# A change to a kernel

A Trainium2 kernel in raw Bass. Each change is traced through the code before it is run; then its result is given, and at the end why.

## The inputs

From the reference program:

~~~python
D_MODEL = 1024
BATCH = 1
SEQ = 256
DEPTH = 2
CHUNK = 64
N_A_LAYERS = DEPTH // 2
N_B_LAYERS = DEPTH - N_A_LAYERS
MIX_WIDTH = D_MODEL
MEM_TOKENS = 256
MEM_HEADS = 4
MEM_WIDTH = D_MODEL // 4
MEM_HEAD_DIM = MEM_WIDTH // MEM_HEADS
A_WIDTH = MIX_WIDTH - MEM_WIDTH
A_HEADS = 4
A_HEAD_DIM = A_WIDTH // A_HEADS
A_CONV = 4
B_HEAD_DIM = 64
B_HEADS = A_WIDTH // B_HEAD_DIM
B_WIDTH = B_HEADS * B_HEAD_DIM
BAND_CHUNKS = 9
BAND = BAND_CHUNKS * CHUNK
KV_PAD = BAND - CHUNK
MAX_REL = 128
REL_SIZE = MAX_REL + CHUNK
D_FF = ((8 * D_MODEL // 3 + 127) // 128) * 128
FFN_CONV = 3
A_IN = 4 * A_WIDTH + 2 * A_HEADS + MEM_WIDTH
B_IN = B_WIDTH + MEM_WIDTH
EPS = 1e-6
GRID_W = 64
CTX_LEN = 256
NA_HEADS = 8
NA_HEAD_DIM = 64
NA_WIDTH = NA_HEADS * NA_HEAD_DIM
NA_KH = 8
NA_KW = 16
HG_HEADS = 4
HG_KEY_DIM = 128
HG_VAL_DIM = 128
HG_KEY = HG_HEADS * HG_KEY_DIM
HG_VAL = HG_HEADS * HG_VAL_DIM
HG_CHUNK = 32
D_FF_2 = 2816
CONV_W = 3
N_EVEN = (DEPTH + 1) // 2
N_ODD = DEPTH // 2
def setup_inputs(seed=0):
    out = dict(first_inputs(seed))
    for name, value in second_inputs(seed + 1).items():
        if name != "x":
            out[name + "_2"] = value
    return out
def setup_inputs(seed=0):
    import zlib
    import numpy as np
    out = dict(_drawn_inputs(seed))
    spreads = {}
    factors = {'a_conv_b': 6.293,
     'ffn_conv_b': 3.687,
     'norm_mix_w_2': 4.556,
     'norm_ffn_w_2': 5.873,
     'na_rpb_2': 8.0,
     'hg_lb_logits_2': 8.0,
     'hg_norm_w_2': 8.0,
     'od_conv_b_2': 64.0,
     'ffn_conv_b_2': 8.0,
     'final_norm_w_2': 8.228}
    for name, (base, spread) in spreads.items():
        noise = np.random.default_rng([zlib.crc32(name.encode()), seed]).standard_normal(out[name].shape)
        drawn = base * np.exp(spread * noise) if base else spread * noise
        out[name] = __import__('jax').numpy.asarray(drawn.astype(out[name].dtype))
    for name, factor in factors.items():
        out[name] = (out[name] * factor).astype(out[name].dtype)
    return out
~~~

## The kernel

This version passes the check below. Parts that the changes do not touch are left out, as marked.

~~~python
import concourse.bass as bass
from concourse import mybir
from contextlib import ExitStack
FP = mybir.dt.float32
FR = mybir.dt.float32r
U32 = mybir.dt.uint32
ACT = mybir.ActivationFunctionType
ALU = mybir.AluOpType
AXX = mybir.AxisListType.X
P = 128
D = 1024
KB = D // P
T = 256
EPS = 1e-6
FF = 2816
NI = FF // 256
RING = 4
SLOTS = 3
TURN = 4
NEG = -1e30
MH, MD = 4, 192
BH = 12
HGH = 4
CH = 32
# ... lines 25 to 38 left out
COLUMN_BLOCKS = 2 * TURN
# ... lines 40 to 62 left out
        self.unit, self.kind, self.half, self.src = unit, kind, half, src
# ... lines 64 to 82 left out
JOBS, NU, LAST, ADA, SPLIT = plan()
# ... lines 84 to 119 left out
VECS = {}
# ... lines 121 to 127 left out
CONS = {}
# ... lines 129 to 134 left out
def build(nc, io, out):
    JN = JOBS
    with ExitStack() as ctx:
# ... lines 138 to 151 left out
        hd_hi = sb("hd_hi", [P, 2, T], FR)
        hd_lo = sb("hd_lo", [P, 2, T], FR)
# ... lines 154 to 158 left out
        ones = sb("ones", [P, P])
# ... lines 160 to 172 left out
        def area(at, *shape):
            n = 1
            for s in shape:
                n *= s
            assert at + n <= arena_floats, (at, n)
            a = arena[:, at:at + n]
            if len(shape) == 1:
                return a
            if len(shape) == 2:
                return a.rearrange("p (a b) -> p a b", b=shape[1])
            return a.rearrange("p (a b c) -> p a b c", b=shape[1], c=shape[2])
        def idle(at, *shape):
            a = t[:].rearrange("p k n -> p (k n)")[:, at:at + (shape[0] * shape[1] if len(shape) > 1 else shape[0])]
            return a.rearrange("p (a b) -> p a b", b=shape[1]) if len(shape) > 1 else a
        g_row = idle(0, 6, T)
# ... lines 188 to 197 left out
        av = area(5120, 2, 768)
        ao = area(6656, 6, T)
        qm = area(8192, 2, T)
        m_arg = area(8704, 384)
        m_e = area(9088, 384)
# ... lines 203 to 209 stand in the diff
        a_p = [area(8704 + 256 * i, 256) for i in range(4)]
# ... lines 211 to 217 stand in the diff
        f_g = area(10240, 2, T)
        f_a = area(10752, 2, T)
        xt = area(4096, 2, D)
        gate_wide = area(6144, D)
        final_rows = area(7168, D)
# ... lines 223 to 256 left out
        def vc(name, c=0, n=1):
            at = VECS[name][0] + c
            return vec[:, at:at + n]
        def cn(name):
            if name in HCONS:
                return idle(*HCONS[name])
            at, w = CONS[name]
            return con[:, at:at + w]
        def psum(name):
            return ctx.enter_context(nc.psum_tensor(name, [P, 512], FP))
        L = [psum("L0"), psum("L1")]
        Dn = [psum(f"D{i}") for i in range(4)]
        M0 = psum("M0")
        N0 = psum("N0")
        ident = cn("ident")
# ... lines 272 to 274 left out
        def chunk_sum(n):
            b, at = ((Dn[1], P), (Dn[2], 0), (Dn[3], 0), (M0, T))[n % 4]
            return b[:, at + n // 4 * P:at + n // 4 * P + P]
        def tile(h, qb, q, k, w, v, mix, bufs, bias=None, needs=None):
            pr = (h % 2) * 64
            return dict(w=w, pr=pr, qb=qb, mix=mix + h // 2, bias=bias, v=v, p=bufs[0], needs=needs,
                        t=bufs[1], q=q[pr:pr + 64, h // 2, qb * P:qb * P + P], k=k(slice(pr, pr + 64), h // 2, w))
        def rpb_and_zeros(n):
            at = arena[:, 10752 + 64 * n:10752 + 64 * n + T]
            return bass.AP(tensor=at.tensor, offset=at.offset, ap=[list(at.ap[0]), [3584 - 64 * n, 2], [1, T]])
# ... lines 285 to 291 left out
        T_B = memory_tiles(1, bqm, (b_p, b_t), "b_qm") + \
            [tile(h, qb, bq, lambda p, c, w: bk[p, c, 0:w], P * (qb + 1),
                  [bv[:, kb, h * 64:h * 64 + 64] for kb in range(qb + 1)], 0, (b_p, b_t),
                  band[:, h, P * qb:P * qb + P * (qb + 1)].unsqueeze(1), f"b_q{h // 4}")
# ... lines 296 to 302 left out
        FB = {0: [L[0], L[1], Dn[2], Dn[3]], 1: [N0, Dn[1], L[0], L[1]], 2: [L[0], L[1], N0, L[0]]}
        def ffn_bank(i, r):
            return FB[i if isinstance(i, int) and i < 2 else 2][r]
        NARROW = ([Dn[0], Dn[1]], [Dn[2][:, 0:T], Dn[2][:, T:512]], [N0[:, 0:T], Dn[3][:, 0:T]])
        WIDE = ([Dn[0], Dn[1], M0], [Dn[2][:], Dn[3][:]], [N0[:, 0:T]])
        ld = {n: sem(f"ld_{n}") for n in ("x", "vec", "con", "gate", "ctx", "band", "nbias", "hcons", "finw", "crow")}
        raw_full = [sem(f"raw_full{i}") for i in range(RING)]
        ld_mem = [sem(f"ld_mem{i}") for i in range(4)]
        ld_first = [sem(f"ld_first{i}") for i in range(3)]
        raw_used = [sem(f"raw_used{i}") for i in range(RING)]
        unit_hi = sem("unit_hi")
        job_done, job_evac = sem("job_done"), sem("job_evac")
# ... lines 315 to 321 stand in the diff
            "ml_post", "ml_rv", "ml_rs", "ml_h", "mix_hi_done", "mix_lo_done", "ffn_half", "ffn_low", "ffn_free", "ffn_y", "ffn_g", "ffn_tap", "ffn_h", "ffn_act", "hdh_done", "hdl_done", "down_done",
            "at_sc", "at_max", "at_exp", "at_nrm", "at_tp", "at_pt", "at_o", "hgf_sig", "hgq_silu",
            "c_row_ready", "xt_turned", "xt_copied", "gate_turned", "gate_copied", "fin_sq", "fin_rv", "fin_rs", "lb_in", "lb_exp", "hg_fg", "hg_g", "hg_b", "hg_bd", "hg_e", "hg_kd", "hg_att", "hg_kdt",
            "hg_am", "hg_u", "hg_st", "hg_o", "hg_sq", "hg_rv", "hg_rs", "hg_sc", "hg_tr", "hg_h", "od_h")}
        MIX = {"memA": 2, "ml": 4, "memB": 6, "B": 12, "hg": 16, "na": 20, "od": 24}
        N_FINAL = 5
# ... lines 328 to 342 left out
        def _(sp):
            for i in range(4):
                c = slice(512 * i, 512 * i + 512)
# ... lines 346 to 354 left out
            with sp.Fori(1, whole) as g:
                for r in range(RING):
                    sp.wait_ge(raw_used[r], g)
                    sp.dma_start(raw[r][:], io["units"][bass.ds(RING * g + r, 1)].rearrange("a p n -> (a p) n")) \
# ... lines 359 to 362 left out
            for n in range(4):
                c = slice(512 * (n % 2), 512 * (n % 2) + 512)
                sp.wait_ge(R["t_done"], KB * N_FINAL + n + 1)
# ... lines 366 to 368 left out
        def _(gp):
            def add_squares(stat_number):
                two, done = sq[:, 0:2, :], SIX.index(stat_number)
                for i in (1, 2):
                    gp.wait_ge(R["sq_done"], 4 * stat_number + i + 1)
                    if i == 2:
                        gp.wait_ge(R["sq_pair"], 2 * done + 1)
                    nc.gpsimd.tensor_tensor(two, two, sq[:, 2 * i:2 * i + 2, :], ALU.add).then_inc(R["sq_pair"], 1)
                gp.wait_ge(R["sq_pair"], 2 * done + 2)
# ... lines 378 to 383 stand in the diff
                gp.wait_ge(R["ml_e"], h + 1)
                for c in (0, T):
                    nc.gpsimd.tensor_tensor(m_e[:, c:c + P], m_e[:, c:c + P], cn("causal"), ALU.mult) \
                        .then_inc(R["ml_mask"], 1)
            gp.wait_ge(R["ml_s"], MH)
            gp.dma_start(t[:], io["ctx"]).then_inc(ld["ctx"], 16)
            add_squares(2)
            gp.wait_ge(R["rs_done"], 4)
# ... lines 392 to 403 left out
        def _(act):
# ... lines 405 to 411 left out
            def rows_out():
                name, j = MODS[copied[0]]
                if copied[0] % 4 == 3:
                    act.wait_ge(*used(j.unit))
                    if copied[0] > 3:
                        act.wait_ge(R["ada_turned"], copied[0] // 4)
                    A.activation(ada_row[:], m_rows, ACT.Copy).then_inc(R["ada_out"], 1)
# ... lines 419 to 432 left out
            def square(src, i):
                A.activation(sq[:, 2 * i:2 * i + 2, :], src[:, 2 * i:2 * i + 2, :], ACT.Square) \
                    .then_inc(R["sq_done"], 1)
            def root(dst=rs[:]):
                stats[0] += 1
                act.wait_ge(R["rv_done"], stats[0])
                A.activation(dst, var[:], ACT.Sqrt).then_inc(R["rs_done"], 1)
# ... lines 440 to 444 left out
            def apply(shift=None, col=0, before=None):
# ... lines 446 to 449 left out
                for k in range(KB):
                    act.wait_ge(R["t_done"], base + k + 1)
# ... lines 452 to 513 left out
            def ffn(name, f, func, token_rows=False, each_block=None):
                j0, at = JOBS[name][0].number, VECS["ffn_conv"][0] + 8 * NI * f
# ... lines 516 to 611 left out
            for i in range(4):
                b2, c = slice(2 * i, 2 * i + 2), slice(512 * i, 512 * i + 512)
                act.wait_ge(ld_mem[i], 16)
                A.activation(h_hi[:, b2, T:512], t[:, b2, :], ACT.Copy).then_inc(R["ctx_hi"], 1)
# ... lines 616 to 619 left out
                A.activation(whi[0][:, c], raw[0][:, c], ACT.Copy).then_inc(R["piece_hi"] if i < 3 else unit_hi, 1)
# ... lines 621 to 632 left out
            def o_sig(n, j):
                dst = ao[:, 2 * n:2 * n + 2, :]
                A.activation(dst, dst, ACT.Sigmoid).then_inc(R["o_sig"], 1)
            def first_silu():
                act.wait_ge(ld["vec"], 16)
                act.wait_ge(R["sc_clear"], 1)
                A.activation(sc[:, :, 6:8], vc("cc", 0, 16).rearrange("p (k n) -> p k n", n=2), ACT.Silu) \
                    .then_inc(R["cc_ready"], 1)
# ... lines 641 to 644 left out
            def forget_logs():
                act.wait_ge(R["gate_in"], 1)
                A.activation(g_row[0:4, 2, :], g_row[0:4, 2, :], ACT.Exp).then_inc(R["gate_e"], 1)
                act.wait_ge(R["gate_e"], 1)
                A.activation(g_row[0:4, 2, :], g_row[0:4, 2, :], ACT.Ln, bias=1.0).then_inc(R["gate_l"], 1)
            attention(T_A, 0, 0, NARROW, BESIDE_A,
                      {JOBS["a_qk0"][0]: first_silu, JOBS["a_qk1"][0]: lambda: q_silu(1, None)}, {6: forget_logs})
            def a_keys(n, j):
                q_silu(n + 2, j)
                if n == 1:
                    upto(JOBS["a_qk"][2].unit + 2)
                    act.wait_ge(R["row_ready"], 1)
                    A.activation(g_row[0:4, 5, :], g_row[0:4, 5, :], ACT.Exp, scale=-1.0).then_inc(R["em_exp"], 1)
# ... lines 658 to 664 left out
            for h in range(MH + 1):
                if h < MH:
# ... lines 667 to 671 left out
                    upto(JOBS["a_o"][2].unit)
                    output_gate(1)
                if h:
                    _, _, pr = pieces(h - 1)
                    act.wait_ge(R["ml_num"], h)
# ... lines 677 to 683 stand in the diff
                if h == 2:
                    output_gate(2)
                if h == 3:
# ... lines 687 to 693 stand in the diff
                    .then_inc(R["mix_hi_done"], 1)
            upto(JOBS["a_out"][0].unit)
            act.wait_ge(ld["ctx"], 16)
            for i in range(4):
                square(t, i)
            jobs("mv1")
            root(rs2)
            def a_rows(n, j):
                square(x, n)
                rows_hi(lambda k: vc("ffn_g", k), n)
# ... lines 704 to 707 left out
            for i in range(4):
                act.wait_ge(R["x_ready"], i + 1)
                square(x, i)
                rows_hi(lambda k: vc("kv_g", k), i)
            for i in range(4):
                rows_hi(lambda k: vc("mix_g", KB + k), i, T)
# ... lines 714 to 719 left out
            def ctx_hi(k, b):
                act.wait_ge(R["ctx_t"], k + 1)
                shift = mod[:].rearrange("p a b c -> p (a b c)")[:, bass.ds(2 * k + 1, 1)]
                A.activation(h_all[:, bass.ds(k, 1), 2 * T:3 * T], ctx_t[b % 2].unsqueeze(1), ACT.Identity, bias=shift) \
# ... lines 724 to 727 left out
            def b_rows(n, j):
                square(x, n)
                rows_hi(lambda k: vc("ffn_g", KB + k), n)
# ... lines 731 to 734 left out
            ffn("ffn1", 1, ACT.Silu, each_block=ctx_hi)
            for i in range(4):
                act.wait_ge(R["x_ready"], 4 + i + 1)
                square(x, i)
                for c in (2 * i, 2 * i + 1):
                    A.activation(sg[:, c, :], x[:, c, :], ACT.Square, scale=vc("fin_g", c)).then_inc(R["sg_done"], 1)
# ... lines 741 to 746 left out
            A.activation(rs2, v1, ACT.Sqrt, scale=EPS).then_inc(R["rs1_done"], 1)
# ... lines 748 to 751 left out
            def of(name, half=0):
                act.wait_ge(job_evac, JOBS[name][half].banked + 1)
# ... lines 754 to 757 left out
            def turned_keys(e):
                act.wait_ge(R["hg_att"], e + 1)
                A.activation(s_kt.rearrange("p a b -> p (a b)"), Dn[1][:], ACT.Copy).then_inc(R["hg_kdt"], 1)
            for e in range(2 * HGH + 3):
# ... lines 762 to 772 left out
                if e < 2 * HGH:
# ... lines 774 to 777 left out
                    A.activation(s_k[s], s_b[s][:, 0:T], ACT.Exp, scale=-1.0).then_inc(R["hg_e"], 1)
# ... lines 779 to 802 left out
                if e >= 2 and e % 2 == 0 and e <= 2 * HGH:
                    h = e // 2 - 1
                    act.wait_ge(R["hg_o"], e)
                    A.activation(hf[1][:, h, 0:T], N0[:, 0:T], ACT.Copy).then_inc(R["hg_sq"], 1)
# ... lines 807 to 810 left out
                if e >= 3 and e % 2 == 1:
                    h = (e - 3) // 2
                    act.wait_ge(R["hg_rv"], h + 1)
                    A.activation(h_rs[:, h, :], h_rs[:, h, :], ACT.Sqrt).then_inc(R["hg_rs"], 1)
# ... lines 815 to 863 left out
            def row_root(tb):
                act.wait_ge(R["fin_rv"], tb + 1)
                A.activation(h_rs[:, tb, 0:1], h_rs[:, tb, 0:1], ACT.Sqrt).then_inc(R["fin_rs"], 1)
# ... lines 867 to 874 left out
        def _(dve):
            V = nc.vector
            steps, made, stats, applied, rounded = [0], [0], [0], [0], [0]
            def step(ins):
                ins.then_inc(dve_step, 1)
                steps[0] = steps[0] + 1
            def sync():
                dve.wait_ge(dve_step, steps[0])
# ... lines 883 to 902 left out
            def pair(ap):
                return ap.rearrange("p (a b) -> p a b", b=T)
            def stat(dim=D):
                dve.wait_ge(R["ss_done"], stats[0] + 1)
# ... lines 907 to 909 left out
                V.reciprocal(var[:], var[:]).then_inc(R["rv_done"], 1)
            def apply(g, src=None, dst=None, shift=None, col=0, before=None, to_h=True):
                src = x if src is None else src
                dst = t if dst is None else dst
                dve.wait_ge(R["rs_done"], stats[0])
                if before:
                    dve.wait_ge(job_done, before)
                for k in range(KB):
                    V.scalar_tensor_tensor(dst[:, k, :], src[:, k, :], g(k), rs[:], ALU.mult, ALU.mult) \
                        .then_inc(R["t_done"], 1)
                if to_h:
                    for q in range(KB):
                        dve.wait_ge(R["h_hi_done"], rounded[0] + q + 1)
                        a, b = h_lo[:, q, col // T, :], h_hi[:, q, col:col + T].bitcast(FP)
                        if shift is None:
                            V.tensor_tensor(a, t[:, q, :], b, ALU.subtract).then_inc(R["h_lo_done"], 1)
# ... lines 926 to 931 left out
            def rows_lo(g, i, col=0):
                for c in (2 * i, 2 * i + 1):
                    dve.wait_ge(R["h_hi_done"], rounded[0] + c + 1)
                    V.scalar_tensor_tensor(h_lo[:, c, col // T, :], x[:, c, :], g(c), h_hi[:, c, col:col + T].bitcast(FP),
                                           ALU.mult, ALU.subtract).then_inc(R["h_lo_done"], 1)
# ... lines 937 to 953 left out
            def attention(tl, t0, g0, mixbase, banks, beside={}, evac=None, after={}):
# ... lines 955 to 957 left out
                for s in range(pairs + 2):
# ... lines 959 to 994 left out
                    if 0 <= s - 2 < pairs and s % 2:
# ... lines 996 to 998 left out
                        V.tensor_tensor(mix_lo[:, m, :], OB[(g0 + gg) % len(OB)], mix_hi[:, m, :].bitcast(FP),
                                        ALU.subtract).then_inc(R["mix_lo_done"], 1)
# ... lines 1001 to 1015 left out
            def ffn(name, f, offsets, gate=None, scaled=True, g=None, early=None, rows=None, looped=None, each_block=None):
                unit, each = ffn_unit(name)
                d0 = SPLIT[JOBS[name][0].unit]
                at = VECS["ffn_conv"][0] + 8 * NI * f
# ... lines 1020 to 1037 left out
                def keep_columns(turn):
# ... lines 1039 to 1042 left out
                    at = turn * (2 * TURN) + 2 * COLUMN_BLOCKS * f
# ... lines 1044 to 1090 left out
                def hidden(i, h_=hd_hi[:], l_=hd_lo[:]):
                    dve.wait_ge(R["hdh_done"], i + (f * NI + 1))
                    V.tensor_tensor(l_, f_h, h_.bitcast(FP), ALU.subtract).then_inc(R["hdl_done"], 1)
                upto(unit(1, -1))
                if not scaled:
                    stat()
                    dve.wait_ge(R["rs_done"], stats[0])
# ... lines 1098 to 1143 left out
                for n in range(4):
# ... lines 1145 to 1159 left out
                    else:
                        for c in range(2):
                            dst = x[:, 2 * n + c, :]
                            ins = V.scalar_tensor_tensor(dst, Dn[n][:, c * T:c * T + T], gate(2 * n + c), dst,
# ... lines 1164 to 1173 left out
            for i in range(4):
                b2, c = slice(2 * i, 2 * i + 2), slice(512 * i, 512 * i + 512)
                dve.wait_ge(R["ctx_hi"], i + 1)
                V.tensor_tensor(h_lo[:, b2, 1, :], t[:, b2, :], h_hi[:, b2, T:512].bitcast(FP), ALU.subtract) \
                    .then_inc(R["ctx_lo"], 1)
                if i < 3:
                    dve.wait_ge(R["piece_hi"], i + 1)
                else:
                    dve.wait_ge(unit_hi, 1)
                V.tensor_tensor(wlo[0][:, c], raw[0][:, c], whi[0][:, c].bitcast(FP), ALU.subtract) \
                    .then_inc(R["piece_lo"] if i < 3 else raw_used[0], 1)
            made[0] = 1
            V.memset(m_rows, 0.0).then_inc(R["rows_clear"], 1)
# ... lines 1187 to 1192 left out
            apply(lambda k: vc("mix_g", k))
            jobs("mv0", to_mkv(0, 1))
            def qk_conv(n, j, b):
                if n >= 2:
                    dve.wait_ge(R["q_silu"], n - 1)
                at = VECS["a_conv"][0] + 10 * n
                return conv(m_y[n % 2], pair(b[:]),
                            [(lambda c, o=o: vec[:, at + 5 * c + o:at + 5 * c + o + 1]) for o in range(4)],
                            lambda c: vec[:, at + 5 * c + 4:at + 5 * c + 5], (0, 1, 2, 3))
            g4 = [g_row[0:4, i, :] for i in range(6)]
# ... lines 1203 to 1210 stand in the diff
                step(V.tensor_tensor(g_row[0:4, 0:2, :], M0[0:4, :].rearrange("p (a b) -> p a b", b=T), bias, ALU.add))
                sync()
                V.scalar_tensor_tensor(g4[2], g4[1], -1.0, g4[1], ALU.mult, ALU.min).then_inc(R["gate_in"], 1)
                step(V.tensor_scalar(g4[1], g4[1], 0.0, None, ALU.min))
            def gate_scans():
                dve.wait_ge(R["gate_l"], 1)
                sync()
                step(V.tensor_tensor(g4[1], g4[1], g4[2], ALU.subtract))
                sync()
                step(V.tensor_tensor_scan(g4[3], ones[0:4, 0:1].to_broadcast([4, T]), g4[1], 0.0, ALU.mult, ALU.add))
                sync()
                step(V.tensor_tensor(g4[0], g4[0], g4[3], ALU.subtract))
                sync()
                step(V.tensor_tensor_scan(g4[4], g4[0], g4[0], 0.0, ALU.max, ALU.max))
                sync()
                step(V.tensor_tensor(g4[5], g4[3], g4[4], ALU.add))
                sync()
                V.tensor_scalar(g4[4], g4[4], -1.0, None, ALU.mult).then_inc(R["row_ready"], 1)
            def gate_columns():
                dve.wait_ge(R["acol_T"], 1)
# ... lines 1231 to 1241 stand in the diff
            jobs("a_qk", lambda n, j, b: qk_conv(n + 2, j, b), {2: gate_columns}, rest_behind=(3,))
            def output_gate(n):
                j = JOBS["a_o"][n]
                dve.wait_ge(job_done, j.number + 1)
                V.tensor_copy(ao[:, 2 * n:2 * n + 2, :], pair(bank(j)[:])).then_inc(job_evac, 1)
            upto(JOBS["a_o"][2].unit)
            output_gate(0)
            def weight_logs(h):
                dve.wait_ge(R["ml_s"], h + 1)
                step(V.tensor_copy(m_em[h % 2], Dn[1][:, T:512]))
                step(V.tensor_scalar(m_arg[:, 0:T], Dn[1][:, 0:T], g_col[:, 0, h:h + 1], 0.0, ALU.add, ALU.min))
                V.tensor_scalar(m_arg[:, T:T + P], Dn[1][:, P:T], g_col[:, 1, h:h + 1], 0.0, ALU.add, ALU.min) \
                    .then_inc(R["ml_arg"], 1)
            def weigh(h):
                dve.wait_ge(R["ml_mask"], 2 * h + 2)
                V.scalar_tensor_tensor(m_p, Dn[0][:, 0:384], MD ** -0.5, m_e, ALU.mult, ALU.mult) \
# ... lines 1258 to 1285 stand in the diff
            output_gate(1)
            for h in range(MH):
                if h + 1 < MH:
                    weight_logs(h + 1)
                numerator(h)
                if h + 1 < MH:
# ... lines 1292 to 1298 left out
            dve.wait_ge(R["ml_rs"], 1)
            for h in range(MH):
                full, half, pr = pieces(h)
                hp = slice(pr, pr + 64)
                V.tensor_tensor(m_hm[:, full, :], ao[:, full, :], m_v[:, h, :], ALU.mult).then_inc(R["ml_h"], 1)
                V.tensor_tensor(m_hm[hp, half, :], ao[hp, half, :], m_v[hp, h, :], ALU.mult).then_inc(R["ml_h"], 1)
            for i in range(2):
                b3 = slice(3 * i, 3 * i + 3)
                dve.wait_ge(R["ml_h"], 4 * i + 4)
                dve.wait_ge(R["mix_hi_done"], MIX["memA"] + i + 1)
                V.tensor_tensor(mix_lo[:, b3, :], m_hm[:, b3, :], mix_hi[:, b3, :].bitcast(FP), ALU.subtract) \
                    .then_inc(R["mix_lo_done"], 1)
            def modulation(layer, c0, c1, ready, gains, fin=None):
                at = c0 if layer or c0 < 16 else c0 - 16
                dve.wait_ge(R["ada_turned"], (at + c1 - c0) // 8)
                bias = vc("ada_b", 48 * layer + c0, c1 - c0).unsqueeze(2).to_broadcast([P, c1 - c0, 2])
                step(V.tensor_tensor(mod[:, layer, c0:c1, :], m_cols[:, at:at + c1 - c0, :], bias, ALU.add))
                sync()
                for slot, blk, c, name, at in gains:
                    step(V.scalar_tensor_tensor(gain[:, slot, :], mod[:, layer, blk:blk + KB, c], 1.0,
                                                vc(name, at, KB), ALU.add, ALU.mult))
                sync()
                if fin is not None:
                    step(V.tensor_tensor(gain[:, fin, :], gain[:, fin, :], vc("fin_g", 0, KB), ALU.mult))
                    sync()
                V.tensor_copy(mod_mark[:], ones[:, 0:1]).then_inc(R["mod_ready"], 1)
# ... lines 1325 to 1329 left out
            residual("a_out", g=lambda k: vc("ffn_g", k))
            dve.wait_ge(R["c_row_ready"], 1)
            ffn("ffn0", 0, CAUSAL3, scaled=False, g=lambda k: vc("kv_g", k))
            for i in range(4):
                rows_lo(lambda k: vc("mix_g", KB + k), i, T)
            upto(JOBS["kv_v0"][0].unit)
            stat()
            dve.wait_ge(R["rs_done"], stats[0])
            def store_k(n):
                return lambda b: V.tensor_tensor(bk[:, 2 * n:2 * n + 2, :], pair(b[:]), over_rows(rs[:]), ALU.mult)
            def store_v(n):
                def run(b):
                    step(V.tensor_scalar(bv[:, 0, 256 * n:256 * n + 256], b[:, 0:T], rs_col[:, 0:1], None, ALU.mult))
                    return V.tensor_scalar(bv[:, 1, 256 * n:256 * n + 256], b[:, T:512], rs_col[:, 1:2], None, ALU.mult)
# ... lines 1344 to 1352 left out
            stores = {}
# ... lines 1354 to 1362 left out
            V.tensor_tensor(lb[:, 1], lg[:, 1], lb[:, 2], ALU.subtract).then_inc(R["lb_in"], 1)
# ... lines 1364 to 1389 left out
            dve.wait_ge(R["ss_done"], stats[0] + 1)
# ... lines 1391 to 1395 left out
            V.reciprocal(var[:], var[:]).then_inc(R["rv_done"], 1)
# ... lines 1397 to 1474 left out
            def store(j):
                dve.wait_ge(job_done, j.number + 1)
                b = bank(j)[:]
                V.tensor_copy(homes[j], b if j.kind == "fm2" else pair(b)).then_inc(job_evac, 1)
            def store_nq(n):
                j = JOBS["e_nq"][n]
                dve.wait_ge(job_done, j.number + 1)
                V.tensor_scalar(nq[:, 2 * n:2 * n + 2, :], pair(bank(j)[:]), 0.125, None, ALU.mult).then_inc(job_evac, 1)
# ... lines 1483 to 1485 left out
            for n, j in enumerate(JOBS["e_hi0"]):
                dve.wait_ge(job_done, j.number + 1)
                V.tensor_copy(hv[:, 2 * n:2 * n + 2, 0:256], pair(bank(j)[:])).then_inc(job_evac, 1)
# ... lines 1489 to 1492 left out
            for i in range(1, passes + 4):
# ... lines 1494 to 1508 left out
                if i >= 5 and i % 2 == 1:
                    h = (i - 5) // 2
                    dve.wait_ge(R["mix_hi_done"], MIX["B"] + h + 1)
                    V.tensor_tensor(mix_lo[:, 4 + h, :], hf[0][:, h, T:512], mix_hi[:, 4 + h, :].bitcast(FP),
                                    ALU.subtract).then_inc(R["mix_lo_done"], 1)
# ... lines 1514 to 1541 left out
            def noise_columns():
# ... lines 1543 to 1546 left out
                V.tensor_copy(mod_mark[:], ones[:, 0:1]).then_inc(R["mod_ready"], 1)
# ... lines 1548 to 1561 left out
            V.memset(m_rows, 0.0).then_inc(R["rows_clear"], 1)
# ... lines 1563 to 1574 left out
            def short_conv(n):
                dve.wait_ge(job_evac, JOBS["o_cu"][2 * n + 1].banked + 1)
                at = VECS["od_conv"][0] + 8 * n
# ... lines 1578 to 1583 left out
            def short_lo(n):
                dve.wait_ge(R["mix_hi_done"], MIX["na"] + n + 1)
                V.tensor_tensor(mix_lo[:, 2 * n:2 * n + 2, :], ocv, mix_hi[:, 2 * n:2 * n + 2, :].bitcast(FP),
                                ALU.subtract).then_inc(R["mix_lo_done"], 1)
# ... lines 1588 to 1614 left out
            def row_scale(n):
                c = slice(512 * (n % 2), 512 * (n % 2) + 512)
                dve.wait_ge(R["fin_rs"], n // 2 + 1)
                V.scalar_tensor_tensor(t_rows[:, n // 2, c], xt[:, n // 2, c], h_rs[:, n // 2, 0:1], final_rows[:, c],
                                       ALU.mult, ALU.mult).then_inc(R["t_done"], 1)
# ... lines 1620 to 1633 left out
        def _(pe):
            mm = nc.tensor.matmul
# ... lines 1636 to 1644 left out
            def job(j, first=False, h_base=None, mixed=None, parts=(0, 1), order=range(KB), mid=None, begin=True, end=True,
# ... lines 1646 to 1656 left out
                def product(part, k, start, stop, terms=((0, 0), (0, 1), (1, 0))):
# ... lines 1658 to 1665 left out
                    else:
                        dst = b[:, part * 256:part * 256 + 256]
                        at = (c0 if j.kind == "tm" else j.half * T) + part * P
# ... lines 1669 to 1709 left out
            def turn(n):
                pe.wait_ge(R["ada_out"], n + 1)
                for c in range(2):
                    ins = mm(m_cols[:, 8 * n + c:8 * n + 8:2, :], ada_row[:, c * P:c * P + P], cn("fold"), start=True, stop=True)
                ins.then_inc(R["ada_turned"], 1)
# ... lines 1715 to 1725 left out
            def sums(i):
                pe.wait_ge(R["sq_done"], 4 * stats[0] + i + 1)
                for k in (2 * i, 2 * i + 1):
                    ins = mm(N0[:, 0:T], ones[:, 0:P], sq[:, k, :], start=k == 0, stop=k == KB - 1)
                if i == 3:
                    ins.then_inc(R["ss_done"], 1)
# ... lines 1732 to 1735 left out
            def last_sums():
# ... lines 1737 to 1740 left out
                pe.wait_ge(R["sq_six"], SIX.index(stats[0]) + 1)
                mm(N0[:, 0:T], ones[:, 0:P], sq[:, 0, :], start=True, stop=False)
                pe.wait_ge(R["sq_done"], 4 * stats[0] + 4)
                for k in (6, 7):
                    ins = mm(N0[:, 0:T], ones[:, 0:P], sq[:, k, :], start=False, stop=k == 7)
                ins.then_inc(R["ss_done"], 1)
# ... lines 1747 to 1802 left out
            def boundary_sums(i):
                pe.wait_ge(R["sq_done"], 4 * stats[0] + i + 1)
# ... lines 1805 to 1809 left out
                if i == 3:
                    ins.then_inc(R["ss_done"], 1)
                    stats[0] += 1
            def x_turns():
                for n in range(4):
                    at = (n // 2) * P
# ... lines 1816 to 1826 left out
            def ffn(name, f, mid=None, behind=sums, token_rows=False, then=None):
# ... lines 1828 to 1869 left out
                def chunk(unit_used, slot, i, which):
                    pe.wait_ge(*unit_used)
                    w = weights(slot)
                    for part in range(2):
                        r = 2 * which + part
                        if isinstance(i, int) and i == 1 and part == 0 and which == 0:
                            pe.wait_ge(R["rv_done"], stats[0])
# ... lines 1877 to 1886 left out
                def down(unit_used, slot, i, first=False):
# ... lines 1888 to 1890 left out
                    if token_rows:
                        for kt in range(2):
                            for n in range(4):
                                at, c = (n // 2) * P, 512 * (n % 2)
# ... lines 1895 to 1905 left out
                def last_down():
# ... lines 1907 to 1911 left out
                    if token_rows:
                        for n in range(4):
                            at, c = (n // 2) * P, 512 * (n % 2)
# ... lines 1915 to 1957 left out
            def first_ready(k):
                pe.wait_ge(R["ctx_lo"], k // 2 + 1)
                if k < 6:
                    pe.wait_ge(R["piece_lo"], k // 2 + 1)
# ... lines 1962 to 1964 left out
            pe.wait_ge(R["ones_set"], 1)
            stat()
            jobs("mv0")
            def gate_products():
                pe.wait_ge(ld["gate"], 16)
                pe.wait_ge(R["rows_clear"], 1)
                for i in range(2):
                    for g in range(4):
                        ins = mm(m_rows[32 * g:32 * g + 8, :], gw[:, 2 * g + i, :], t[:, 2 * g + i, :],
                                 start=i == 0, stop=i == 1)
                ins.then_inc(R["gate_parts"], 1)
            def gate_fold():
                pe.wait_ge(R["gate_copy"], 1)
                for which in range(2):
                    ins = mm(M0[0:4, which * T:which * T + T], cn("fold")[:, 4 * which:4 * which + 4], ada_row[:],
# ... lines 1980 to 1986 left out
            for tb in range(2):
                ins = nc.tensor.transpose(M0[:, 4 * tb:4 * tb + 4], g_row[0:4, 0, tb * P:tb * P + P],
                                          ident[0:4, 0:4])
            ins.then_inc(R["acol_T"], 1)
            job(JOBS["a_o"][0])
# ... lines 1992 to 2000 stand in the diff
                       start=True, stop=False)
                    ins = mm(Dn[0][:, c:c + w], ak[hp, half, sb_ * P:sb_ * P + P], aq[hp, half, q0:T],
                             start=False, stop=True)
                ins.then_inc(R["ml_s"], 1)
            def weighted(dst, lhs):
                mm(dst, lhs(0), m_p[:, 0:T], start=True, stop=False)
                return mm(dst[:, P:T], lhs(1), m_p[:, T:T + P], start=False, stop=True)
            pe.wait_ge(R["em_ready"], 1)
            pe.wait_ge(R["q_silu"], 6)
            pe.wait_ge(R["cc_ready"], 1)
            pe.wait_ge(R["rows_clear"], 2)
# ... lines 2012 to 2014 left out
            for h in range(MH):
                full, half, pr = pieces(h)
                hp = slice(pr, pr + 64)
                pe.wait_ge(R["ml_p"], h + 1)
                if h + 1 < MH:
                    scores(h + 1)
# ... lines 2021 to 2036 stand in the diff
            jobs("mk1")
            turn(1)
            jobs("mv1")
            pe.wait_ge(R["ml_post"], MH)
            stat()
# ... lines 2042 to 2045 left out
            pe.wait_ge(R["rs_done"], stats[0])
            for tb in range(2):
                ins = mm(Dn[2][:, tb:tb + 1], rs[0:1, tb * P:tb * P + P], ones[0:1, 0:1], start=True, stop=True)
# ... lines 2049 to 2055 left out
            def split_entry(ja, jb):
# ... lines 2057 to 2059 left out
                def still(half, k):
                    return [q[:, k, half * P:half * P + P] for q in w]
# ... lines 2062 to 2070 left out
                for k in range(KB):
                    pe.wait_ge(R["h_hi_done"], h_in[0] + k + 1)
                    for half, dst, c1 in ((0, ba[:, 0:T], T), (1, bb[:], 512)):
                        for which in range(2):
                            mm(dst, still(half, k)[which], moving(k, 0, c1)[0], start=half == 1 and k == 0 and which == 0,
                               stop=False, skip_group_check=True)
                for k in range(KB):
                    pe.wait_ge(R["h_lo_done"], h_in[0] + k + 1)
                    ins = mm(ba[:, 0:T], still(0, k)[0], moving(k, 0, T)[1], start=False, stop=k == KB - 1,
# ... lines 2080 to 2082 left out
                    ins = mm(bb[:], still(1, k)[0], moving(k, 0, 512)[1], start=False, stop=k == KB - 1,
# ... lines 2084 to 2098 left out
            for e in range(2 * HGH):
# ... lines 2100 to 2112 left out
                if e == 0:
                    pe.wait_ge(R["ada_out"], 3)
# ... lines 2115 to 2134 left out
                for tb in range(2):
                    for c in range(4):
                        at = (4 * tb + c) * CH
# ... lines 2138 to 2152 left out
            pe.wait_ge(R["rows_clear"], 3)
# ... lines 2154 to 2206 left out
    by_name.update(b_q2=np.stack([bw[2], bo[0], bo[1]]))
# ... lines 2208 to 2288 left out
~~~

## The check

Each version is built for the chip and then run in the instruction-level simulator with its race detector on. The run must end, and the outputs must be finite and agree with the reference within bounds. A version can fail by a data race, a semaphore race, a deadlock, NaN or inf, wrong values, a read of memory that it has not written, or a refusal by the build. The simulator fills memory that was never written with NaN and refuses most reads of bytes that still belong to an earlier tile.

## Change 1, to the kernel above

~~~diff
--- before.py
+++ after.py
@@ -203,7 +203,7 @@
         m_p = area(9472, 384)
         m_em = [area(9856, T), area(10112, T)]
         m_d = area(10368, T)
-        m_d2 = area(10624, T)
+        m_sum = area(10624, T)
         m_sq = area(10880, 2, T)
         m_v = area(11392, MH, T)
         m_y = [m_sq, area(11392, 2, T)]
@@ -211,7 +211,12 @@
         a_t = area(9728, 2, 256)
         m_hm = aq
         g_col = area(12432, 2, 4)
-        m_sel = area(12440, 4, P)
+        v_one = area(12440, 2, MH * P)
+        rows_two = hd_hi[:].rearrange("p a b -> p (a b)")
+        pick = hd_lo[:].rearrange("p a b -> p (a b)").rearrange("p (h n) -> p h n", n=P)
+        def v_halves(n):
+            at = v_one[:, :, n * P:n * P + P]
+            return bass.AP(tensor=at.tensor, offset=at.offset, ap=[list(at.ap[0]), [MH * P, 2], [P + 64, 2], [1, 64]])
         f_y = area(8704, 2, T)
         f_s = area(9216, 2, T)
         f_h = area(9728, 2, T)
@@ -315,7 +320,7 @@
         out_done = sem("out_done")
         dve_step, act_step = sem("dve_step"), sem("act_step")
         R = {n: sem(n) for n in (
-            "ones_set", "sc_clear", "cc_ready", "rows_clear", "ada_out", "ada_turned", "ctx_hi", "ctx_lo", "piece_hi", "piece_lo", "sq_done", "sq_pair", "sq_six", "ss_done", "rv_done", "rs_done", "t_done",
+            "ones_set", "sc_clear", "pick_clear", "ml_fold", "cc_ready", "rows_clear", "ada_out", "ada_turned", "ctx_hi", "ctx_lo", "piece_hi", "piece_lo", "sq_done", "sq_pair", "sq_six", "ss_done", "rv_done", "rs_done", "t_done",
             "h_hi_done", "h_lo_done", "rs_turn", "ctx_t", "sg_done", "v1_done", "rs1_done", "x_ready", "mod_ready", "q_silu", "o_sig",
             "gate_parts", "gate_copy", "gate_T", "gate_in", "gate_e", "gate_l", "row_ready", "em_exp", "em_ready",
             "acol_T", "acol_ready", "ml_s", "ml_arg", "ml_e", "ml_mask", "ml_p", "ml_num", "ml_sq", "ml_ss",
@@ -378,6 +383,8 @@
                 nc.gpsimd.tensor_tensor(sq[:, 0, :], sq[:, 0, :], sq[:, 1, :], ALU.add).then_inc(R["sq_six"], 1)
             nc.gpsimd.memset(ones[:], 1.0).then_inc(R["ones_set"], 1)
             nc.gpsimd.memset(sc[:], 0.0).then_inc(R["sc_clear"], 1)
+            nc.gpsimd.memset(hd_hi[:].bitcast(FP), 0.0).then_inc(R["pick_clear"], 1)
+            nc.gpsimd.memset(hd_lo[:].bitcast(FP), 0.0).then_inc(R["pick_clear"], 1)
             gp.wait_ge(ld["con"], 16)
             gp.dma_start(c_row, io["crow"]).then_inc(ld["crow"], 16)
             for h in range(MH):
@@ -677,7 +684,7 @@
                     if h > 1:
                         act.wait_ge(R["ml_ss"], h - 1)
                     A.activation(m_sq[:, 0, :], Dn[2][:, 0:T], ACT.Square).then_inc(R["ml_sq"], 1)
-                    A.activation(m_sq[pr:pr + 64, 1, :], Dn[2][pr:pr + 64, T:512], ACT.Square) \
+                    A.activation(m_sq[pr:pr + 64, 1, :], Dn[3][pr:pr + 64, 0:T], ACT.Square) \
                         .then_inc(R["ml_sq"], 1)
                     rows_out()
                     rows_out()
@@ -687,7 +694,7 @@
                     upto(JOBS["mk1"][0].unit)
             upto(JOBS["mv1"][0].unit)
             act.wait_ge(R["ml_rv"], MH)
-            A.activation(m_v, m_v, ACT.Sqrt).then_inc(R["ml_rs"], 1)
+            A.activation(m_v, m_v, ACT.Sqrt, scale=float(MD)).then_inc(R["ml_rs"], 1)
             for i in range(2):
                 act.wait_ge(R["ml_h"], 4 * i + 4)
                 A.activation(mix_hi[:, 3 * i:3 * i + 3, :], m_hm[:, 3 * i:3 * i + 3, :], ACT.Copy) \
@@ -1203,8 +1210,9 @@
             def gate_copy():
                 dve.wait_ge(R["gate_parts"], 1)
                 V.tensor_copy(ada_row[:], m_rows).then_inc(R["gate_copy"], 1)
-                for h in range(MH):
-                    step(V.tensor_copy(m_sel[0:4, h, :], ident[0:4, h:h + 1].to_broadcast([4, P])))
+                dve.wait_ge(R["pick_clear"], 2)
+                for at in (0, 32):
+                    step(V.tensor_copy(pick[at:at + 4], ident[at:at + 4, at:at + 4].unsqueeze(2).to_broadcast([4, MH, P])))
             def gate_rows():
                 dve.wait_ge(R["gate_T"], 1)
                 bias = vc("gate_b", 0, 2)[0:4].unsqueeze(2).to_broadcast([4, 2, T])
@@ -1231,11 +1239,23 @@
                 step(V.tensor_copy(g_col.rearrange("p a b -> p (a b)"), M0[:, 0:8]))
                 dve.wait_ge(R["em_exp"], 1)
                 sync()
-                V.tensor_scalar(g4[5], g4[5], 1e18, None, ALU.min).then_inc(R["em_ready"], 1)
+                step(V.tensor_scalar(g4[5], g4[5], 1e18, None, ALU.min))
+                sync()
+                step(V.tensor_copy(pair(rows_two[0:4]), g_row[0:4, 4:6, :]))
+                sync()
+                V.tensor_tensor(pair(rows_two[32:36]), g_row[0:4, 4:6, :], pair(rows_two[0:4]).bitcast(FP), ALU.subtract) \
+                    .then_inc(R["em_ready"], 1)
                 V.memset(m_rows, 0.0).then_inc(R["rows_clear"], 1)
             jobs("a_qm", lambda n, j, b: V.tensor_scalar(qm, pair(b[:]), 0.125, None, ALU.mult))
-            stores = {JOBS[f"a_v{n}"][0]: (lambda b, n=n: V.tensor_copy(av[:, :, 256 * n:256 * n + 256], pair(b[:])))
-                      for n in range(3)}
+            step(V.memset(v_one, 1.0))
+            def store_av(n):
+                def run(b):
+                    if n % 2 == 0:
+                        half = P if n == 0 else 0
+                        step(V.tensor_copy(v_halves(n), pair(b[:])[:, :, half:half + P].rearrange("p s (c m) -> p s c m", m=64)))
+                    return V.tensor_copy(av[:, :, 256 * n:256 * n + 256], pair(b[:]))
+                return run
+            stores = {JOBS[f"a_v{n}"][0]: store_av(n) for n in range(3)}
             stores.update({JOBS[f"a_qk{n}"][0]: (lambda b, n=n: qk_conv(n, None, b)) for n in range(2)})
             attention(T_A, 0, 0, 0, NARROW, BESIDE_A, stores, {2: gate_copy, 5: gate_rows})
             gate_scans()
@@ -1258,28 +1278,27 @@
                     .then_inc(R["ml_p"], 1)
             def numerator(h):
                 full, half, pr = pieces(h)
-                hp = slice(pr, pr + 64)
+                hp, dp = slice(pr, pr + 64), slice(64 - pr, 128 - pr)
                 dve.wait_ge(R["ml_num"], h + 1)
+                sync()
+                step(V.scalar_tensor_tensor(m_d[dp], Dn[3][dp, 0:T], -1.0, m_em[h % 2][dp], ALU.mult, ALU.max))
+                sync()
+                step(V.scalar_tensor_tensor(m_d[dp], Dn[3][dp, 0:T], 1.0, m_d[dp], ALU.mult, ALU.max))
+                sync()
+                step(V.scalar_tensor_tensor(m_sq[dp, 1, :], m_d[dp], MD * EPS / 64, m_d[dp], ALU.mult, ALU.mult))
+                dve.wait_ge(R["ml_sq"], 2 * h + 2)
+                sync()
+                V.tensor_tensor(m_sum, m_sq[:, 0, :], m_sq[:, 1, :], ALU.add).then_inc(R["ml_fold"], 1)
                 dve.wait_ge(R["o_sig"], min(h + 1, 3))
-                sync()
-                step(V.scalar_tensor_tensor(m_d, Dn[3][:, 0:T], -1.0, m_em[h % 2], ALU.mult, ALU.max))
-                sync()
-                step(V.scalar_tensor_tensor(m_d, Dn[3][:, 0:T], 1.0, m_d, ALU.mult, ALU.max))
-                sync()
-                step(V.scalar_tensor_tensor(m_d2, m_d, EPS, m_d, ALU.mult, ALU.mult))
-                dve.wait_ge(R["ml_sq"], 2 * h + 2)
                 step(V.scalar_tensor_tensor(ao[:, full, :], Dn[2][:, 0:T], vc("a_head", full), ao[:, full, :],
                                             ALU.mult, ALU.mult))
-                step(V.scalar_tensor_tensor(ao[hp, half, :], Dn[2][hp, T:512], vc("a_head", half)[hp],
+                step(V.scalar_tensor_tensor(ao[hp, half, :], Dn[3][hp, 0:T], vc("a_head", half)[hp],
                                             ao[hp, half, :], ALU.mult, ALU.mult))
             def variance(h):
                 dve.wait_ge(R["ml_ss"], h + 1)
                 sync()
-                V.scalar_tensor_tensor(m_v[:, h, :], N0[:, 0:T], 1.0 / MD, m_d2, ALU.mult, ALU.add) \
-                    .then_inc(R["ml_post"], 1)
+                V.tensor_scalar(m_v[:, h, :], N0[:, 0:T], MD * 1e-34, MD * 1e34, ALU.max, ALU.min).then_inc(R["ml_post"], 1)
                 dve.wait_ge(R["ml_post"], h + 1)
-                step(V.tensor_scalar(m_v[:, h, :], m_v[:, h, :], 1e-34, 1e34, ALU.max, ALU.min))
-                sync()
                 V.reciprocal(m_v[:, h, :], m_v[:, h, :]).then_inc(R["ml_rv"], 1)
             weight_logs(0)
             weigh(0)
@@ -1992,9 +2011,7 @@
             def scores(h):
                 full, half, pr = pieces(h)
                 hp = slice(pr, pr + 64)
-                sel = m_sel[0:4, h, :]
-                mm(Dn[1][:, 0:T], sel, g_row[0:4, 4, :], start=True, stop=True)
-                mm(Dn[1][:, T:512], sel, g_row[0:4, 5, :], start=True, stop=True)
+                mm(Dn[1][:], pick[:, h, :], rows_two, start=True, stop=True)
                 for sb_, (c, w) in enumerate(((0, T), (T, P))):
                     q0 = T - w
                     mm(Dn[0][:, c:c + w], ak[:, full, sb_ * P:sb_ * P + P], aq[:, full, q0:T],
@@ -2021,16 +2038,14 @@
                 if h:
                     pe.wait_ge(R["ml_post"], h)
                 weighted(Dn[2][:, 0:T], lambda s: av[:, s, full * P:full * P + P])
-                weighted(Dn[2][hp, T:512], lambda s: av[:, s, half * P + pr:half * P + pr + 64])
-                weighted(Dn[3][:, 0:T], lambda s: ones[:, 0:P]).then_inc(R["ml_num"], 1)
+                weighted(Dn[3][:, 0:T], lambda s: v_one[:, s, h * P:h * P + P]).then_inc(R["ml_num"], 1)
                 if h < 2:
                     job(JOBS["a_o"][2], parts=(h,))
                 else:
                     modulate(2 * h)
                     modulate(2 * h + 1)
-                pe.wait_ge(R["ml_sq"], 2 * h + 2)
-                mm(N0[:, 0:T], ones[:, 0:P], m_sq[:, 0, :], start=True, stop=False)
-                mm(N0[:, 0:T], ones[hp, 0:P], m_sq[hp, 1, :], start=False, stop=True).then_inc(R["ml_ss"], 1)
+                pe.wait_ge(R["ml_fold"], h + 1)
+                mm(N0[:, 0:T], ones[:, 0:P], m_sum, start=True, stop=True).then_inc(R["ml_ss"], 1)
                 if h < 2:
                     modulate(2 * h, h == 0)
                     modulate(2 * h + 1)
~~~

### Trace

1. The hunks in order:
   - `m_d2` becomes `m_sum` at 10624.
   - `m_sel` (12440 to 12952) becomes `v_one` (12440 to 13464). `rows_two` and `pick` are views of `hd_hi` and `hd_lo`, and `v_halves` is new.
   - Semaphores `pick_clear` and `ml_fold` are added.
   - Pool zeroes `hd_hi` and `hd_lo`.
   - ACT squares the half piece from Dn[3] instead of Dn[2], and the final Sqrt gains scale 192.
   - `gate_copy` fills `pick`. `gate_columns` fills `rows_two`.
   - `v_one` gets ones, then values in the `a_v` stores.
   - `numerator` and `variance` are rewritten.
   - PE uses one selection matmul, one combined product into Dn[3], and one sum matmul over `m_sum`.

2. Space. `v_one` ends at 12440 + 2*512 = 13464. `rpb_and_zeros` reaches 10752 + 3584 + 256 = 14592 in the same arena, so the end is in bounds. `m_v` ends at 11392 + 1024 = 12416 and `g_col` at 12440, so there is no overlap there. The placements of `aq`, `ak` and `c_row` are in left-out lines, so a tenant of 12952 to 13464 cannot be excluded or shown.

3. Does `pick` select the right row? Pool's two memsets give `pick_clear` = 2, and DVE waits for 2 before writing. For `at` 0 and 32, `ident[at:at+4, at:at+4]` expands to [4, 4, 128], so pick[p, h, :] is 1 exactly where p equals h, or p - 32 equals h. All other rows are zero in both operands, so K = 128 reads no unwritten bytes. The output is hi[h] + lo[h], columns 0 to 255 from row 4 and 256 to 511 from row 5. That is the old Dn[1] layout, in one 2 KiB bank. The split keeps what single float32r rounding would lose.

4. Who orders the reads of `g_row[0:4, 4:6]`? Row 4's last write increments `row_ready`, which is not a step. ACT waits `row_ready` before its Exp, and DVE waits `em_exp` before the copy, so row 4 is complete. Row 5 has the min step followed by `sync()`. The hi copy is a step and is synced before the subtraction reads it. Both SBUF inputs of the subtraction start at partition 0 and the output starts at 32. `em_ready` rises on the last write and PE waits for it. The earlier syncs also carry the `pick` copies.

5. Are bytes of `hd_hi` or `hd_lo` lost to the FFN? `scores(3)` is the last printed PE read of them. The printed later user is the FFN hidden stage, behind later PE products. PE matmuls complete in order by the Trainium skill page "TensorE: Matmul & The Clock Gate", so a wait on a later product covers these reads. The exact ACT wait before the hidden write is left out.

6. `v_halves` indices. Head width 192 gives half blocks 1 and 4. Store n = 0 takes `half = P`, block 1 of blocks 0 and 1. Store n = 2 takes offset 0, block 4. The access pattern steps 512 for the token block, 192 for the second head and 1 over 64 columns. From head 0 that gives columns 0 to 63, and 192 to 255, which is head 1's upper half. From head 2 it reaches head 3's upper half. Source and destination are both [P, 2, 2, 64]. `pieces` is left out, but the use of `half * P + pr` agrees with this alternation. Store n = 1 has no half block. Every other column stays 1.

7. Is `v_one` ordered? The memset is a step before the attention, and the copies come later on the same DVE queue after waits on jobs. It is a write after a write, with any intervening `sync()` in left-out attention lines. The Trainium skill measures a stale same-engine read-after-write and reports no write overtaking a write; the order rests on such a `sync()`. No printed fault follows. PE first reads `v_one` after `ml_p`, beyond many syncs. The extra bank read in `store_av` precedes the copy that carries `job_evac`, and `store_v` has the same form.

8. Algebra. For head 0, Dn[3] rows 0 to 63 are numerator and 64 to 127 the sum of weights. ACT writes squares to `m_sq[0:64, 1]`. DVE writes 192*EPS/64 * d² to `m_sq[64:128, 1]`. Summing 128 partitions of `m_sum` gives sum(num²) + 192*EPS*d² = 192 * (mean + EPS*d²). After the reciprocal, Sqrt with scale 192 yields the old value. The clamps scale by 192 also, so the Sqrt input is still at most 1e34. With d at 1e18 the new term is about 3e30, which is finite.

9. Do ACT and DVE collide in Dn[3]? ACT reads `pr:pr+64` while DVE reads `dp`, the other 64 partitions. For pr = 0 these are quadrants 0, 1 against 2, 3, and for pr = 64 the reverse. The Trainium skill page "PSUM — Partial Sum Buffer" states that different quadrants of one bank run clean together. DVE touches `Dn[3][hp]` and Dn[2] only after `ml_sq` >= 2h + 2, when ACT has finished.

10. Reuse of `m_sq` and `m_sum`. The fold of head h waits `ml_sq` and `sync()`, so both writers are done. In head 1, ACT overwrites what was DVE's part only after `ml_ss` >= 1, which follows `ml_fold` 1. DVE overwrites the other part after `ml_num` 2; PE reached that only past `ml_post` 1, which follows `ml_ss` 1 and so the fold. The same chain frees `m_sum`. Heads 2 and 3 repeat it with counts 2 and 3. For head 0, `q_silu` >= 6 before the scores covers ACT's reads of `m_y[0]`, the alias of `m_sq`.

11. Reuse of Dn[3] and N0. The last numerator steps are synced in `variance` before `ml_post`, and PE waits `ml_post` >= h before rewriting Dn[3]. N0's reader increments `ml_post` itself. The in-place reciprocal waits for `ml_post` h + 1.

12. Could it lock? `ml_fold` needs `ml_num` and `ml_sq`, and neither needs `ml_ss` of the same head. The `o_sig` wait has moved after the fold, so PE's sum depends on less than before. The fold totals 4 and PE waits for 1 to 4.

13. Legality. Pool touches SBUF only, each DVE instruction has at most one PSUM input, and starts are 0, 32 or 64. The memsets go through `bitcast(FP)` into storage that a float32r matmul reads; zero is exact in either form, and the Trainium skill does not say that such a producer is refused.

14. Weighing: no printed line leads to a failure. The riskiest new access is the shared use of Dn[3] by ACT and DVE, closed by the quadrant split of `hp` and `dp` and by the `ml_sq` wait. The residue is the unseen tenant of 12952 to 13464 and the float32r memset. The forecast is that the version passes.

Verdict before the run: it passes the check (chance of passing: 77 in 100).

### Result

The version passed the check. It also gave the right result on a Trainium2 chip.

## Why change 1 passed

A near version failed with a data race:

~~~text
PsumBankConflict: PSUM bank conflict (core 0): DVE READ(D2) and the earlier Activation READ(D2) both use PSUM bank 4, partitions 64-95, and nothing orders them: the earlier instruction is Activation instruction #69 and engine DVE is only synchronized with Activation instructions through #66.
Prior Instruction I-323 : ACT Activation wait:S[ml_num]>=1 out=[dt.float32@arena_set+10880:[[14848, 128], [1, 256]]] in=[dt.float32@D2_set:[[512, 128], [1, 256]], 0, 1, 0] func=ActivationFunctionType.Square  update:S[ml_sq]++1
[cut]
~~~

From that version to this one:

~~~diff
--- before.py
+++ after.py
@@ -685,5 +685,5 @@
                         act.wait_ge(R["ml_ss"], h - 1)
                     A.activation(m_sq[:, 0, :], Dn[2][:, 0:T], ACT.Square).then_inc(R["ml_sq"], 1)
-                    A.activation(m_sq[pr:pr + 64, 1, :], Dn[2][pr:pr + 64, T:512], ACT.Square) \
+                    A.activation(m_sq[pr:pr + 64, 1, :], Dn[3][pr:pr + 64, 0:T], ACT.Square) \
                         .then_inc(R["ml_sq"], 1)
                     rows_out()
@@ -1282,7 +1282,7 @@
                 dve.wait_ge(R["ml_num"], h + 1)
                 sync()
-                step(V.scalar_tensor_tensor(m_d[dp], Dn[2][dp, T:512], -1.0, m_em[h % 2][dp], ALU.mult, ALU.max))
-                sync()
-                step(V.scalar_tensor_tensor(m_d[dp], Dn[2][dp, T:512], 1.0, m_d[dp], ALU.mult, ALU.max))
+                step(V.scalar_tensor_tensor(m_d[dp], Dn[3][dp, 0:T], -1.0, m_em[h % 2][dp], ALU.mult, ALU.max))
+                sync()
+                step(V.scalar_tensor_tensor(m_d[dp], Dn[3][dp, 0:T], 1.0, m_d[dp], ALU.mult, ALU.max))
                 sync()
                 step(V.scalar_tensor_tensor(m_sq[dp, 1, :], m_d[dp], MD * EPS / 64, m_d[dp], ALU.mult, ALU.mult))
@@ -1293,5 +1293,5 @@
                 step(V.scalar_tensor_tensor(ao[:, full, :], Dn[2][:, 0:T], vc("a_head", full), ao[:, full, :],
                                             ALU.mult, ALU.mult))
-                step(V.scalar_tensor_tensor(ao[hp, half, :], Dn[2][hp, T:512], vc("a_head", half)[hp],
+                step(V.scalar_tensor_tensor(ao[hp, half, :], Dn[3][hp, 0:T], vc("a_head", half)[hp],
                                             ao[hp, half, :], ALU.mult, ALU.mult))
             def variance(h):
@@ -2039,5 +2039,5 @@
                     pe.wait_ge(R["ml_post"], h)
                 weighted(Dn[2][:, 0:T], lambda s: av[:, s, full * P:full * P + P])
-                weighted(Dn[2][:, T:512], lambda s: v_one[:, s, h * P:h * P + P]).then_inc(R["ml_num"], 1)
+                weighted(Dn[3][:, 0:T], lambda s: v_one[:, s, h * P:h * P + P]).then_inc(R["ml_num"], 1)
                 if h < 2:
                     job(JOBS["a_o"][2], parts=(h,))
~~~

The easiest place to break was the bank that holds the sum of weights. After `ml_num`, ACT squares `Dn[2][:, 0:T]` over all 128 partitions, while DVE computes `m_d[dp]` without yet waiting for `ml_sq`.

In this version `m_d[dp]` is read from `Dn[3][dp, 0:T]`. ACT's only printed read of that bank in the per-head loop is `Dn[3][pr:pr + 64, 0:T]`. For head 0, ACT holds partitions 0 to 63 and DVE 64 to 127; for the next head they swap. The halves are whole quadrants. DVE turns to `Dn[2]` and `Dn[3][hp, 0:T]` only after `dve.wait_ge(R["ml_sq"], 2 * h + 2)`, when both squares are complete.

The near version put the combined product in `Dn[2][:, T:512]`, and DVE read `Dn[2][dp, T:512]`. Its message names ACT's I-323, the full square with input at D2 over 128 partitions, against a DVE read of D2 in partitions 64-95. The DVE instruction's text is cut, but the first `m_d[dp]` step is the likely one, since `dp` starts at 64 for head 0. Different columns did not help.

The rule, in the message and on the skill page about PSUM, is that two engines' accesses to one bank and quadrant need ordering, two reads included.

The trace in hindsight. Step 9 decided it, with the split of `Dn[3]` by quadrant and the `ml_sq` wait before `Dn[2]`.

Step 12 is false in "PE's sum depends on less than before". The old sum waited only for `ml_sq` at 2h + 2. The new one waits for `ml_fold`, which needs that same count and the DVE steps before the fold. Its conclusion that nothing locks still holds.

Steps 2, 5 and 7 rested partly on left-out lines: the tenant of 12952 to 13464, the later ACT wait, and the syncs in `attention`. The pass raised no fault at any of them. It also settles that the build accepts the memsets through `bitcast(FP)` of step 13.

To carry over. When a change moves a matmul result to another PSUM bank or adds an early reader, list each engine's accesses by bank and 32-partition quadrant between the producer's semaphore and the next wait. Disjoint columns, or two reads, do not remove the conflict.
